# A change to a kernel

A Trainium2 kernel in Tile for eight cores. Each change is traced through the code before it is run; then its result is given, and at the end why.

## The inputs

From the reference program:

~~~python
D_MODEL = 2048
BATCH = 1
SEQ = 256
DEPTH = 1
N_MIXERS = 2
N_HEADS = 16
HEAD_DIM = D_MODEL // N_HEADS
MOBA_BLOCK = 256
MOBA_TOPK = 3
Q_CHUNK = 64
CONV_WIDTH = 31
N_GROUPS = 4
EXPERTS_PER_GROUP = 8
TOP_K_EXPERTS = 2
D_EXPERT = D_MODEL // 4
LN_EPS = 1e-5
NEG_INF = -1e30
DEEPNORM_ALPHA = (2.0 * DEPTH) ** 0.25
DEEPNORM_BETA = (8.0 * DEPTH) ** -0.25
N_ATTN_LAYERS = (DEPTH + N_MIXERS - 1) // N_MIXERS
N_CONV_LAYERS = DEPTH // N_MIXERS
kernel_name = "hybrid_moba_conformer_hmoe_deepnorm"
_drawn_inputs = setup_float32
def setup_float32(seed: int = 0) -> dict:
    key = jax.random.key(0)
    ks = jax.random.split(key, 24)
    D, F, G, E = D_MODEL, D_EXPERT, N_GROUPS, EXPERTS_PER_GROUP
    f32 = jnp.float32
    nrm = lambda k, shape, s: jax.random.normal(k, shape, f32) * s
    ones_n = lambda k, shape: 1.0 + 0.02 * jax.random.normal(k, shape, f32)
    qkv_scale = jnp.concatenate([jnp.ones((2 * D,), f32), jnp.full((D,), DEEPNORM_BETA, f32)])
    return {
        "x": jax.random.normal(ks[0], (BATCH, SEQ, D), f32),
        "attn_w_qkv": nrm(ks[1], (N_ATTN_LAYERS, D, 3 * D), D ** -0.5) * qkv_scale,
        "attn_w_o": nrm(ks[2], (N_ATTN_LAYERS, D, D), DEEPNORM_BETA * D ** -0.5),
        "conv_w_pw1": nrm(ks[3], (N_CONV_LAYERS, D, 2 * D), D ** -0.5),
        "conv_b_pw1": nrm(ks[4], (N_CONV_LAYERS, 2 * D), 0.02),
        "conv_w_dw": nrm(ks[5], (N_CONV_LAYERS, CONV_WIDTH, D), CONV_WIDTH ** -0.5),
        "conv_b_dw": nrm(ks[6], (N_CONV_LAYERS, D), 0.02),
        "conv_ln_g": ones_n(ks[7], (N_CONV_LAYERS, D)),
        "conv_ln_b": nrm(ks[8], (N_CONV_LAYERS, D), 0.02),
        "conv_w_pw2": nrm(ks[9], (N_CONV_LAYERS, D, D), DEEPNORM_BETA * D ** -0.5),
        "mix_ln_g": ones_n(ks[10], (DEPTH, D)),
        "mix_ln_b": nrm(ks[11], (DEPTH, D), 0.02),
        "moe_w_grp": nrm(ks[12], (DEPTH, D, G), D ** -0.5),
        "moe_b_grp": nrm(ks[13], (DEPTH, G), 0.01),
        "moe_w_rt": nrm(ks[14], (DEPTH, D, G, E), D ** -0.5),
        "moe_b_rt": nrm(ks[15], (DEPTH, G, E), 0.01),
        "moe_w_gate": nrm(ks[16], (DEPTH, G, E, D, F), D ** -0.5),
        "moe_w_up": nrm(ks[17], (DEPTH, G, E, D, F), D ** -0.5),
        "moe_w_down": nrm(ks[18], (DEPTH, G, E, F, D), DEEPNORM_BETA * F ** -0.5),
        "ffn_ln_g": ones_n(ks[19], (DEPTH, D)),
        "ffn_ln_b": nrm(ks[20], (DEPTH, D), 0.02),
    }
def setup_float32(seed=0):
    import zlib
    import numpy as np
    out = dict(_drawn_inputs(seed))
    spreads = {}
    factors = {'moe_b_grp': 25.932, 'moe_b_rt': 29.125, 'ffn_ln_g': 8.497, 'ffn_ln_b': 8.367}
    for name, (base, spread) in spreads.items():
        noise = np.random.default_rng([zlib.crc32(name.encode()), seed]).standard_normal(out[name].shape)
        drawn = base * np.exp(spread * noise) if base else spread * noise
        out[name] = __import__('jax').numpy.asarray(drawn.astype(out[name].dtype))
    for name, factor in factors.items():
        out[name] = (out[name] * factor).astype(out[name].dtype)
    return out
def setup_inputs():
    return {k: jnp.asarray(v).astype(jnp.bfloat16) for k, v in setup_float32(0).items()}
~~~

## The kernel

This version passes the check below. Parts that the changes do not touch are left out, as marked.

~~~python
import math
import numpy as np
from concourse import bass, mybir
from concourse.libnrt import PhysicalAddress
from concourse.masks import make_identity
from concourse.replica_groups import get_dma_mask_from_physical, logical_to_physical_core_id
BF = mybir.dt.bfloat16
F32 = mybir.dt.float32
ALU = mybir.AluOpType
ACT = mybir.ActivationFunctionType
AX = mybir.AxisListType
P = 128
D = 2048
KC = D // P
NH = 16
HD = 128
FE = 512
NE = 4
CAP = 64
LIM = 64
OVC = 192
OVH = OVC // 2
NBLK = 4
ALPHA = 2.0 ** 0.25
EPS = 1e-5
SCALE = HD ** -0.5
RG = [list(range(8))]
def input_shard_spec():
    return {
        "attn_w_o": (None, "core_a", ("core_b", "hbm")),
        "moe_w_gate": (None, ("core_a", "core_b"), "hbm", None, None),
        "moe_w_up": (None, ("core_a", "core_b"), "hbm", None, None),
        "moe_w_down": (None, ("core_a", "core_b"), "hbm", None, None),
    }
def _table():
    tab = np.zeros((8, P, 16), np.float32)
    for r in range(8):
        tab[r, :, 2] = 16.0 * r
        tab[r, :, 4 + r // 2] = 1.0
        tab[r, :, 8 + r % 2] = 1.0
    return tab
def _key_bias():
    import ml_dtypes
    kb = np.zeros((8, 3, 2, 256), ml_dtypes.bfloat16)
    for r in range(8):
        for h in range(2):
            left = np.float32(2.0 ** (-8.0 * (2 * r + h + 1) / NH)) * np.arange(256, dtype=np.float32)
            for i in range(3):
                kb[r, i, h] = left.astype(ml_dtypes.bfloat16)
                left = left - kb[r, i, h].astype(np.float32)
    return kb.reshape(8, 3, 512)
class Throttle:
    def __init__(self, tc, depth):
        self.tc, self.depth, self.hist = tc, depth, []
    def __call__(self, inst):
        if len(self.hist) >= self.depth:
            self.tc.add_manual_dep(
                inst.ins, self.hist[-self.depth].ins.name,
                mybir.DependencyInfo(mybir.DependencyClass.Sync, mybir.DependencyReason.DATA),
                reason="bounded queue depth",
            )
        self.hist.append(inst)
        return inst
def kernel(tc, ins, outs):
    nc = tc.nc
    KB = 1024
    V, A, G, T, SP = nc.vector, nc.scalar, nc.gpsimd, nc.tensor, nc.sync
# ... lines 68 to 74 left out
    down_d = ins["moe_w_down"][0, 0]
# ... lines 76 to 85 left out
    ):
        thr = Throttle(tc, 3)
        def ptile(shape, dt, name, tag, bufs):
            return ps.tile(shape, dt, name=name, tag=tag, bufs=bufs)
        xs = big.tile([P, 2, D], BF, name="xs", offset=96 * KB)
        wq = big.tile([P, KC, 256], BF, name="wq", offset=104 * KB)
        wk = big.tile([P, KC, 256], BF, name="wk", offset=112 * KB)
        wv = big.tile([P, KC, 256], BF, name="wv", offset=120 * KB)
        xT = big.tile([P, KC, 256], BF, name="xT", offset=128 * KB)
        oT_all = big.tile([P, 2, 4, 256], BF, name="oT_all", offset=136 * KB)
        ysend = big.tile([P, 2, 256], BF, name="ysend", offset=140 * KB)
        yrecv = big.tile([P, 2, 256], BF, name="yrecv", offset=141 * KB)
        wo = big.tile([P, 8, 512], BF, name="wo", offset=144 * KB)
        z_all = big.tile([P, 8, 334], F32, name="z_all", offset=152 * KB)
        zn = big.tile([P, 2, D], BF, name="zn", offset=163 * KB)
        x_v = x.rearrange("(c p) d -> p c d", p=P)
        pct = sm.tile([P, 16], F32, name="pct")
        kb = big.tile([3, 512], BF, name="kb", offset=64 * KB)
        xc = sm.tile([P, 2, 256], BF, name="xc")
        w36l = sm.tile([P, 4, 36], BF, name="w36l")
        gbl = sm.tile([P, 4, 2], BF, name="gbl")
        bcol = sm.tile([36, 1], BF, name="bcol")
        gbc = sm.tile([KC, 2, P], BF, name="gbc")
        lnv = big.tile([NBLK, 4, 512], BF, name="lnv", offset=70 * KB)
        def ld(dst, src):
            return SP.dma_start(out=dst, in_=src)
        def wsrc(base, hh):
            return wqkv[:, bass.ds(sp_pid * 256 + base, 256)].rearrange("(k p) f -> p k f", p=P)[:, 8 * hh:8 * hh + 8, :]
# ... lines 114 to 132 left out
        for i in range(2):
            col = (sp_pid // 4) * 256 if i == 0 else 256 - (sp_pid // 4) * 256
            ld(wo[:, :, 256 * i:256 * i + 256], wo_d[:, bass.ds(col, 256)].rearrange("(h p) f -> p h f", p=P))
        LNV = ("mix_ln_g", "mix_ln_b", "ffn_ln_g", "ffn_ln_b")
        def ld_lnv(i):
            ld(lnv[:, i, :], ins[LNV[i]][0].rearrange("(b c) -> b c", c=512))
        gu = []
        def load_gu(e):
            t_ = big.tile([P, 2, KC, FE], BF, name=f"gu{e}", offset=(0, 32, 64, 96)[e] * KB)
            gu.append(t_)
            for i, w in enumerate((gate_d, up_d)):
                wv_ = w[e].rearrange("(k p) f -> p k f", p=P)
                for q in range(4):
                    if e == 0 and i == 0:
                        ld_lnv(q)
                    thr(SP.dma_start(out=t_[:, i, 4 * q:4 * q + 4, :], in_=wv_[:, 4 * q:4 * q + 4, :]))
        load_gu(0)
        load_gu(1)
        warm = big.tile([P, 256], BF, name="warm", offset=65 * KB)
        V.memset(warm[:], 0.0)
        V.tensor_copy(out=warm[:, 0:1], in_=warm[:, bass.ds(v_pid // 2, 1)])
        identb = sm.tile([P, P], BF, name="identb")
        make_identity(nc, identb[:])
        onesb = sm.tile([P, P], BF, name="onesb")
        G.memset(onesb[:], 1.0)
        cmask = big.tile([P, P], BF, name="cmask", offset=65 * KB + 512)
        G.memset(cmask[:], 0.0)
        G.affine_select(out=cmask[:], in_=cmask[:], compare_op=ALU.is_ge, fill=-1e30, base=0,
                        pattern=[[-1, P]], channel_multiplier=1)
        utri = sm.tile([P, P], BF, name="utri")
        G.affine_select(out=utri[:], in_=onesb[:], compare_op=ALU.is_gt, fill=0.0, base=0,
                        pattern=[[1, P]], channel_multiplier=-1)
        identf = sm.tile([P, P], F32, name="identf")
        make_identity(nc, identf[:])
        iota_s = sm.tile([P, 8, CAP], F32, name="iota_s")
        G.iota(iota_s[:], pattern=[[0, 8], [1, CAP]], base=0, channel_multiplier=0,
               allow_small_or_imprecise_dtypes=True)
        iota_q = sm.tile([P, 16], F32, name="iota_q")
        G.iota(iota_q[:], pattern=[[-1, 16]], base=0, channel_multiplier=1,
               allow_small_or_imprecise_dtypes=True)
        halfc = sm.tile([P, 2], F32, name="halfc")
        G.memset(halfc[:], -0.5)
        I32 = mybir.dt.int32
        dif = big.tile([P, 2, P], I32, name="dif", offset=68 * KB)
        G.iota(dif[:, 0], pattern=[[1, P]], base=P, channel_multiplier=-1)
        V.tensor_scalar(out=dif[:, 1], in0=dif[:, 0], scalar1=15, scalar2=None, op0=ALU.bitwise_and)
        V.tensor_scalar(out=dif[:, 0], in0=dif[:, 0], scalar1=31, scalar2=None, op0=ALU.bitwise_and)
        blk = sm.tile([P, P], F32, name="blk")
        V.tensor_scalar(out=blk[:], in0=dif[:, 0], scalar1=0, scalar2=1.0 / D, op0=ALU.is_equal, op1=ALU.mult)
        sel = sm.tile([P, 2, 32], BF, name="sel")
        V.memset(sel[:], 0.0)
        for c in range(2):
            V.tensor_scalar(out=sel[:, c, :].rearrange("p (q c) -> p q c", c=2)[:, :, c], in0=dif[:, 1, 0:16], scalar1=0, scalar2=None, op0=ALU.is_equal)
        blkrow = sm.tile([NBLK, P], BF, name="blkrow")
        G.affine_select(out=blkrow[:], in_=onesb[0:NBLK, :], compare_op=ALU.is_ge, fill=0.0, base=0,
                        pattern=[[1, P]], channel_multiplier=-32)
        G.affine_select(out=blkrow[:], in_=blkrow[:], compare_op=ALU.is_ge, fill=0.0, base=31,
                        pattern=[[-1, P]], channel_multiplier=32)
        selT = sm.tile([P, 2, 32], BF, name="selT")
        V.memset(selT[:], 0.0)
        for c in range(2):
            V.tensor_scalar(out=selT[:, c, :].rearrange("p (q c) -> p q c", c=2)[:, :, c], in0=iota_q[:], scalar1=pct[:, 2:3], scalar2=None,
                            op0=ALU.is_equal)
        with tc.manual_schedule(engines={mybir.EngineType.PE}):
            pwarm = ptile([P, 256], F32, "pwarm", "sc", 2)
# ... lines 198 to 200 left out
            for c in range(2):
                for hh in range(2):
                    pt = ptile([P, 8, P], BF, f"pt{c}{hh}", "mm" if c else "tp", 4 if c else 2)
                    for k in range(8):
                        T.transpose(out=pt[:, k, :], in_=xs[:, c, (8 * hh + k) * P:(8 * hh + k + 1) * P], identity=identb[:])
                    ev[hh](out=xT[:, 8 * hh:8 * hh + 8, c * P:(c + 1) * P], in_=pt[:])
            qkT = big.tile([P, 4, 256], BF, name="qkT", offset=74 * KB)
            for i, w in enumerate((wq, wk)):
                for h in range(2):
                    pq = ptile([P, 256], F32, f"pq{i}{h}", "mm", 4)
                    for k in range(KC):
                        T.matmul(out=pq[:], lhsT=w[:, k, h * HD:(h + 1) * HD], rhs=xT[:, k, :], start=k == 0, stop=k == KC - 1)
                    if i == 0:
                        A.activation(out=qkT[:, h, :], in_=pq[:], func=ACT.Copy, scale=SCALE)
                    else:
                        V.tensor_copy(out=qkT[:, 2 + h, :], in_=pq[:])
            prs = {}
            for h in range(2):
                for c in range(2):
                    nk = P * (c + 1)
                    psc = ptile([P, 256], F32, f"sc{h}{c}", "mm" if h else "sc", 4 if h else 2)
                    T.matmul(out=psc[:, :nk], lhsT=onesb[0:3, :], rhs=kb[:, 256 * h:256 * h + nk], start=True, stop=False)
                    T.matmul(out=psc[:, P * c:nk], lhsT=identb[:], rhs=cmask[:], start=False, stop=False)
                    T.matmul(out=psc[:, :nk], lhsT=qkT[:, h, c * P:(c + 1) * P], rhs=qkT[:, 2 + h, :nk], start=False, stop=True)
                    nmx = sm.tile([P, 1], F32, name=f"nmx{h}{c}", tag="nmx", bufs=4)
                    V.tensor_reduce(out=nmx[:], in_=psc[:, :nk], axis=AX.X, op=ALU.max, negate=True)
                    pr = big.tile([P, 256], BF, name=f"pr{h}{c}", offset=66 * KB + 512 * (2 * h + c))
                    sme = sm.tile([P, 1], F32, name=f"sme{h}{c}", tag="sme", bufs=4)
                    A.activation(out=pr[:, :nk], in_=psc[:, :nk], func=ACT.Exp, bias=nmx[:], accum_out=sme[:])
                    rc = sm.tile([P, 1], F32, name=f"rc{h}{c}", tag="rc", bufs=4)
                    V.reciprocal(out=rc[:], in_=sme[:])
                    V.tensor_scalar(out=pr[:, :nk], in0=pr[:, :nk], scalar1=rc[:], scalar2=None, op0=ALU.mult)
                    prs[h, c] = pr
            vs = big.tile([P, 2, 256], BF, name="vs", offset=76 * KB)
            oT = big.tile([P, 2, 256], BF, name="oT", offset=77 * KB)
            pTs = []
            for c in range(2):
                pv = ptile([P, 256], F32, f"pv{c}", "mm", 4)
                for k in range(KC):
                    T.matmul(out=pv[:], lhsT=xT[:, k, c * P:(c + 1) * P], rhs=wv[:, k, :], start=k == 0, stop=k == KC - 1)
                ev[c](out=vs[:, c, :], in_=pv[:])
                if c == 1:
                    break
                for h in range(2):
# ... lines 245 to 247 left out
                    pT = big.tile([P, 3, P], BF, name=f"pT{h}", offset=78 * KB + 768 * h)
                    ev[1 - h](out=pT[:], in_=ptp[:])
                    pTs.append(pT)
            for h in range(2):
                po = ptile([P, 2, P], F32, f"po{h}", "mm", 4)
                for i, (qc, kc) in enumerate(((0, 0), (1, 0), (1, 1))):
                    T.matmul(out=po[:, qc, :], lhsT=vs[:, kc, h * HD:(h + 1) * HD], rhs=pTs[h][:, i, :],
                             start=kc == 0, stop=kc == qc)
                ev[h](out=oT[:, h, :], in_=po[:].rearrange("p c t -> p (c t)"))
        xTo = big.tile([P, 2, 256], BF, name="xTo", offset=80 * KB)
        V.tensor_copy(out=xTo[:], in_=xT[:, bass.ds((v_pid % 4) * 4 + (v_pid // 4) * 2, 2), :])
        pay = sm.tile([P, 334], F32, name="pay")
        payf = pay[:, 256:332].rearrange("p (c s) -> p c s", c=2)
        G.memset(pay[:, 332:334], 0.0)
        gb32 = sm.tile([P, 4, 2], F32, name="gb32")
        w36f = sm.tile([P, 4, 36], F32, name="w36f")
        for i in range(2):
            half = bass.ds((v_pid // 4) * 2 if i == 0 else 2 - (v_pid // 4) * 2, 2)
            V.tensor_copy(out=gb32[:, 2 * i:2 * i + 2], in_=gbl[:, half])
            V.tensor_copy(out=w36f[:, 2 * i:2 * i + 2], in_=w36l[:, half])
        gW = sm.tile([P, 4, 36], F32, name="gW")
        for c in range(4):
            V.tensor_scalar(out=gW[:, c, :], in0=w36f[:, c, :], scalar1=gb32[:, c, 0:1], scalar2=None, op0=ALU.mult)
        gbT = sm.tile([P, 2, KC], F32, name="gbT")
        lnb = sm.tile([P, 4, 512], BF, name="lnb")
        load_gu(2)
        load_gu(3)
        zf = sm.tile([P, 2, 256], F32, name="zf")
        def keep_warm(name, src, n):
            pw = ptile([P, 512], F32, name, "sc", 2)
            for _ in range(n):
                T.matmul(out=pw[:], lhsT=src[:, 0:P], rhs=src, start=True, stop=True)
        with (
            tc.collective(replica_groups=RG, shared_outs=[oT_all[:], yrecv[:], z_all[:]], sems=5) as cc,
            tc.manual_schedule(engines={mybir.EngineType.PE}),
        ):
# ... lines 284 to 299 left out
            V.tensor_copy(out=xc[:], in_=pxc[:])
            p36 = ptile([36, 2], F32, "p36", "mm", 4)
            for c in range(2):
                T.matmul(out=p36[:], lhsT=w36f[:, c, :], rhs=gb32[:, c, :], start=c == 0, stop=c == 1)
            V.tensor_copy(out=pay[0:36, 332:333], in_=p36[:, 0:1])
            V.scalar_tensor_tensor(out=pay[0:36, 333:334], in0=bcol[:], scalar=0.125, in1=p36[:, 1:2], op0=ALU.mult, op1=ALU.add)
            pg = ptile([P, 2, KC], BF, "pg", "tp", 2)
            for i in range(2):
                T.transpose(out=pg[:, i, :], in_=gbc[:, i, :], identity=identb[:KC, :KC])
            V.tensor_copy(out=gbT[:], in_=pg[:])
            for i in range(4):
                pl = ptile([P, 512], F32, f"pl{i}", "mm", 4)
                T.matmul(out=pl[:], lhsT=blkrow[:], rhs=lnv[:, i, :], start=True, stop=True)
                A.copy(out=lnb[:, i, :], in_=pl[:])
            keep_warm("pwarm1", lnb[:, 3, :], 10)
            zT = big.tile([P, 4, 256], F32, name="zT", offset=163 * KB)
            yo = big.tile([P, 2, 256], F32, name="yo", offset=167 * KB)
            pys = [ptile([P, 512], F32, f"py{c}", "mm", 4) for c in range(2)]
            for c in range(2):
                for h in range(2):
# ... lines 320 to 322 left out
                A.copy(out=ysend[:, c, :], in_=pys[c][:, 256:512])
                V.scalar_tensor_tensor(out=zf[:, c, :], in0=xc[:, c, :], scalar=ALPHA, in1=pys[c][:, 0:256], op0=ALU.mult, op1=ALU.add)
                A.copy(out=yo[:, c, :], in_=pys[c][:, 256:512])
            for c in range(2):
                pz = ptile([P, 4, P], F32, f"pz{c}", "mm", 4)
                for j in range(4):
                    src = zf[:, c, j * P:(j + 1) * P] if j < 2 else yo[:, c, (j - 2) * P:(j - 1) * P]
                    T.transpose(out=pz[:, j, :], in_=src, identity=identf[:])
                V.tensor_copy(out=zT[:, :, c * P:(c + 1) * P], in_=pz[:])
            for c in range(2):
                plg = ptile([P, 36], F32, f"plg{c}", "mm", 4)
                for j in range(4):
                    T.matmul(out=plg[:], lhsT=zT[:, j, c * P:(c + 1) * P], rhs=gW[:, j, :], start=j == 0, stop=j == 3)
                V.tensor_copy(out=payf[:, c, 0:36], in_=plg[:])
            z1 = sm.tile([P, 2, 256], F32, name="z1")
            sq = sm.tile([P, 2, 256], F32, name="sq")
            for arm in tc.SwitchCoreId([mybir.EngineType.Pool], n=128):
                rank = arm.logical % 8
                dst = logical_to_physical_core_id(arm.logical - rank + (rank + 4) % 8)
                to = PhysicalAddress.from_phys(dst)
                mask = get_dma_mask_from_physical(arm.pa.phys, dst)
                for c in range(2):
                    cc.remote_dma(yrecv[:, c, :], ysend[:, c, :], remote_sem=cc.sems[2 + c], pid=to.pnc,
                                  routing_id=to.rid, dma_engine_mask=mask)
            for c in range(2):
                cc.wait_inc(cc.sems[2 + c], 8, acquire=[yrecv[:, c, :]])
                V.scalar_tensor_tensor(out=z1[:, c, :], in0=yrecv[:, c, :], scalar=1.0, in1=zf[:, c, :], op0=ALU.mult, op1=ALU.add,
                                       accum_out=payf[:, c, 36:37])
                A.activation(out=sq[:, c, :], in_=z1[:, c, :], func=ACT.Square, accum_out=payf[:, c, 37:38])
                V.tensor_copy(out=pay[:, c * 128:(c + 1) * 128].bitcast(BF), in_=z1[:, c, :])
            inc = cc.remote_dma_broadcast_einops(z_all[:], pay[:], remote_sem=cc.sems[4], repeat="R p f -> S p R f")
            cc.wait_inc(cc.sems[4], inc, acquire=[z_all[:]])
            ss = sm.tile([36, 2], F32, name="ss")
            V.tensor_reduce(out=ss[:], in_=z_all[0:36, :, 332:334].rearrange("p r s -> p s r"), axis=AX.X, op=ALU.add)
            SC = ptile([P, 2, 36], F32, "SC", "mm", 4)
            for i in range(2):
                T.matmul(out=SC[:, i, :], lhsT=ss[:, i:i + 1].to_broadcast([36, P]), rhs=identf[0:36, 0:36], start=True, stop=True)
            zw = z_all[:].rearrange("p r f -> p (r f)")[:, 0:256].bitcast(BF)
            keep_warm("pwarm2", zw, 12)
        tot = sm.tile([P, 2, 38], F32, name="tot")
        for c in range(2):
            V.tensor_reduce(out=tot[:, c, :],
                            in_=z_all[:, :, 256 + 38 * c:256 + 38 * (c + 1)].rearrange("p r s -> p s r"),
                            axis=AX.X, op=ALU.add)
        nmu = sm.tile([P, 2], F32, name="nmu")
        V.tensor_scalar(out=nmu[:], in0=tot[:, :, 36], scalar1=-1.0 / D, scalar2=None, op0=ALU.mult)
        nmu2 = sm.tile([P, 2], F32, name="nmu2")
        V.tensor_tensor(out=nmu2[:], in0=nmu[:], in1=nmu[:], op=ALU.mult)
        var = sm.tile([P, 2], F32, name="var")
        V.scalar_tensor_tensor(out=var[:], in0=tot[:, :, 37], scalar=1.0 / D, in1=nmu2[:], op0=ALU.mult, op1=ALU.subtract)
        V.tensor_scalar(out=var[:], in0=var[:], scalar1=0.0, scalar2=EPS, op0=ALU.max, op1=ALU.add)
        rstd = sm.tile([P, 2], F32, name="rstd")
        G.tensor_tensor(out=rstd[:], in0=var[:], in1=halfc[:], op=ALU.pow)
        L = sm.tile([P, 2, 36], F32, name="L")
        for c in range(2):
            V.scalar_tensor_tensor(out=L[:, c, :], in0=SC[:, 0, :], scalar=nmu[:, c:c + 1], in1=tot[:, c, 0:36],
                                   op0=ALU.mult, op1=ALU.add)
        for c in range(2):
            V.scalar_tensor_tensor(out=L[:, c, :], in0=L[:, c, :], scalar=rstd[:, c:c + 1], in1=SC[:, 1, :],
                                   op0=ALU.mult, op1=ALU.add)
        nmr = sm.tile([P, 2], F32, name="nmr")
        G.tensor_tensor(out=nmr[:], in0=nmu[:], in1=rstd[:], op=ALU.mult)
        for c in range(2):
            zo = zn[:, c, :].rearrange("p (k a f) -> p a k f", k=4, a=2)
            zi = z_all[:, :, c * 128:(c + 1) * 128].bitcast(BF).rearrange("p (a k) f -> p a k f", a=2)
            if c == 0:
                A.activation(out=zo, in_=zi, func=ACT.Identity, scale=rstd[:, 0:1], bias=nmr[:, 0:1])
            else:
                G.tensor_scalar(out=zo, in0=zi, scalar1=nmu[:, 1:2], scalar2=rstd[:, 1:2], op0=ALU.add, op1=ALU.mult)
        gm = sm.tile([P, 2], F32, name="gm")
        V.tensor_reduce(out=gm[:], in_=L[:, :, 0:4], axis=AX.X, op=ALU.max)
        e8 = sm.tile([P, 2, 8], F32, name="e8")
        V.tensor_copy(out=e8[:], in_=L[:, :, bass.ds((v_pid // 2) * 8 + 4, 8)])
        own1 = sm.tile([P, 2], F32, name="own1")
        V.tensor_tensor(out=own1[:], in0=L[:, :, bass.ds(v_pid // 2, 1)].rearrange("p c o -> p (c o)"), in1=gm[:], op=ALU.is_ge)
        m8 = sm.tile([P, 2, 8], F32, name="m8")
        for c in range(2):
            V.max(out=m8[:, c, :], in_=e8[:, c, :])
        e4 = sm.tile([P, 2, 4], F32, name="e4")
        V.tensor_copy(out=e4[:], in_=e8[:, :, bass.ds((v_pid % 2) * 4, 4)])
        maskb = sm.tile([P, 2, 4], BF, name="maskb")
        for c in range(2):
            V.tensor_scalar(out=maskb[:, c, :], in0=e4[:, c, :], scalar1=m8[:, c, 1:2], scalar2=own1[:, c:c + 1],
                            op0=ALU.is_ge, op1=ALU.mult)
        ppos = ptile([P, 2, 4], F32, "ppos", "mm", 4)
        T.matmul(out=ppos[:, 0, :], lhsT=utri[:], rhs=maskb[:, 0, :], start=True, stop=True)
        T.matmul(out=ppos[:, 1, :], lhsT=onesb[:], rhs=maskb[:, 0, :], start=True, stop=False)
        T.matmul(out=ppos[:, 1, :], lhsT=utri[:], rhs=maskb[:, 1, :], start=False, stop=True)
        pos = sm.tile([P, 2, 4], F32, name="pos")
        V.tensor_scalar(out=pos[:], in0=maskb[:], scalar1=-1000.0, scalar2=1000.0, op0=ALU.mult, op1=ALU.add)
        V.tensor_tensor(out=pos[:], in0=ppos[:], in1=pos[:], op=ALU.add)
        pov = sm.tile([P, 2, 4], F32, name="pov")
        G.tensor_scalar(out=pov[:], in0=pos[:], scalar1=-float(LIM), scalar2=None, op0=ALU.add)
        if LIM < CAP:
            far = sm.tile([P, 2, 4], F32, name="far")
            V.tensor_scalar(out=far[:], in0=pos[:], scalar1=float(LIM), scalar2=1000.0, op0=ALU.is_ge, op1=ALU.mult)
            V.tensor_tensor(out=pos[:], in0=pos[:], in1=far[:], op=ALU.add)
        Pm = sm.tile([P, 2, NE * CAP], BF, name="Pm")
        for c in range(2):
            V.tensor_tensor(out=Pm[:, c, :].rearrange("p (e s) -> p e s", e=NE), in0=iota_s[:, 0:4],
                            in1=pos[:, c, :].unsqueeze(2).to_broadcast([P, 4, CAP]), op=ALU.is_equal)
        xgT = big.tile([P, KC, NE * CAP], BF, name="xgT", offset=128 * KB)
        for k in range(KC):
            px = ptile([P, NE * CAP], F32, f"px{k}", "mm", 4)
            for c in range(2):
                T.matmul(out=px[:], lhsT=zn[:, c, k * P:(k + 1) * P], rhs=Pm[:, c, :], start=c == 0, stop=c == 1)
            if k % 2 == 0:
                V.tensor_scalar(out=xgT[:, k, :], in0=px[:], scalar1=gbT[:, 0, k:k + 1], scalar2=gbT[:, 1, k:k + 1],
                                op0=ALU.mult, op1=ALU.add)
            else:
                A.activation(out=xgT[:, k, :], in_=px[:], func=ACT.Identity, scale=gbT[:, 0, k:k + 1], bias=gbT[:, 1, k:k + 1])
        y_ov = big.tile([P, 2, D], BF, name="y_ov", offset=152 * KB)
        gsh = sm.tile([P, 2, 4], F32, name="gsh")
        V.tensor_tensor(out=gsh[:], in0=L[:, :, 0:4], in1=gm[:].unsqueeze(2).to_broadcast([P, 2, 4]), op=ALU.subtract)
        A.activation(out=gsh[:], in_=gsh[:], func=ACT.Exp)
        gs = sm.tile([P, 2], F32, name="gs")
        V.tensor_reduce(out=gs[:], in_=gsh[:], axis=AX.X, op=ALU.add)
        d8 = sm.tile([P, 2, 2], F32, name="d8")
        V.tensor_tensor(out=d8[:], in0=m8[:, :, 0:2], in1=m8[:, :, 0:1].to_broadcast([P, 2, 2]), op=ALU.subtract)
        A.activation(out=d8[:], in_=d8[:], func=ACT.Exp)
        es = sm.tile([P, 2], F32, name="es")
        V.tensor_reduce(out=es[:], in_=d8[:], axis=AX.X, op=ALU.add)
        V.tensor_tensor(out=es[:], in0=es[:], in1=gs[:], op=ALU.mult)
        V.reciprocal(out=es[:], in_=es[:])
        ex4 = sm.tile([P, 2, 4], F32, name="ex4")
        V.tensor_tensor(out=ex4[:], in0=e4[:], in1=m8[:, :, 0:1].to_broadcast([P, 2, 4]), op=ALU.subtract)
        A.activation(out=ex4[:], in_=ex4[:], func=ACT.Exp)
        comb = sm.tile([P, 2, 4], F32, name="comb")
        for c in range(2):
            V.scalar_tensor_tensor(out=comb[:, c, :], in0=ex4[:, c, :], scalar=es[:, c:c + 1], in1=maskb[:, c, :],
                                   op0=ALU.mult, op1=ALU.mult)
        Pc = sm.tile([P, 2, NE * CAP], BF, name="Pc")
        G.tensor_tensor(out=Pc[:].rearrange("p c (e s) -> p (c e) s", e=NE),
                        in0=Pm[:].rearrange("p c (e s) -> p (c e) s", e=NE),
                        in1=comb[:].rearrange("p c e -> p (c e)").unsqueeze(2).to_broadcast([P, 8, CAP]), op=ALU.mult)
        G.memset(y_ov[:], 0.0)
        pcnt = ptile([P, 4], F32, "pcnt", "mm", 4)
        for c in range(2):
            T.matmul(out=pcnt[:], lhsT=onesb[:], rhs=maskb[:, c, :], start=c == 0, stop=c == 1)
        cntm = sm.tile([P, 1], F32, name="cntm")
        V.tensor_reduce(out=cntm[:], in_=pcnt[:], axis=AX.X, op=ALU.max)
        cnti = sm.tile([P, 1], mybir.dt.int32, name="cnti")
        V.tensor_copy(out=cnti[:], in_=cntm[:])
        PT = sm.tile([P, 2, 256], BF, name="PT")
        for pr_ in range(2):
            pp = ptile([P, 2, P], BF, f"pp{pr_}", "tp", 2)
            for c in range(2):
                T.transpose(out=pp[:, c, :], in_=Pc[:, c, pr_ * P:(pr_ + 1) * P], identity=identb[:])
            V.tensor_copy(out=PT[:, pr_, :], in_=pp[:].rearrange("p c t -> p (c t)"))
        pres = ptile([P, 512], F32, "pres", "mm", 4)
        for b in range(NBLK):
            for c in range(2):
                T.matmul(out=pres[32 * b:32 * b + 32, :], lhsT=selT[:, c, :], rhs=zn[:, c, 512 * b:512 * b + 512],
                         start=c == 0, stop=c == 1, tile_position=(0, 32 * b))
        ax = sm.tile([P, 512], F32, name="ax")
        V.scalar_tensor_tensor(out=ax[:], in0=pres[:], scalar=ALPHA, in1=lnb[:, 0, :], op0=ALU.mult, op1=ALU.mult)
        V.scalar_tensor_tensor(out=ax[:], in0=lnb[:, 1, :], scalar=ALPHA, in1=ax[:], op0=ALU.mult, op1=ALU.add)
        def overflow():
            cv = nc.values_load(cnti[0:1, 0:1], min_val=0, max_val=256)
            with tc.If(cv > LIM):
                B0 = 136 * KB
                iov = big.tile([P, OVC], BF, name="iov", offset=B0 + 15 * KB + 512)
                G.iota(iov[:], pattern=[[1, OVC]], base=0, channel_multiplier=0, allow_small_or_imprecise_dtypes=True)
                with tc.For_i(0, NE, 1) as e:
                    pc_e = sm.tile([P, 2, 2], F32, name="pc_e")
                    V.tensor_copy(out=pc_e[:, 0, :], in_=pov[:, :, bass.ds(e, 1)].rearrange("p c o -> p (c o)"))
                    V.tensor_copy(out=pc_e[:, 1, :], in_=comb[:, :, bass.ds(e, 1)].rearrange("p c o -> p (c o)"))
                    Pov = big.tile([P, 2, 192], BF, name="Pov", offset=160 * KB)
                    Pco = big.tile([P, 2, 192], BF, name="Pco", offset=160 * KB + 768)
                    for c in range(2):
                        V.tensor_scalar(out=Pov[:, c, :OVC], in0=iov[:], scalar1=pc_e[:, 0, c:c + 1], scalar2=None, op0=ALU.is_equal)
                        V.tensor_scalar(out=Pco[:, c, :OVC], in0=Pov[:, c, :OVC], scalar1=pc_e[:, 1, c:c + 1], scalar2=None, op0=ALU.mult)
                    xgo = big.tile([P, KC, OVC], BF, name=f"xgo", offset=B0)
                    for k in range(KC):
                        px = ptile([P, OVC], F32, f"pxo{k}", "mm", 4)
                        for c in range(2):
                            T.matmul(out=px[:], lhsT=zn[:, c, k * P:(k + 1) * P], rhs=Pov[:, c, :OVC], start=c == 0, stop=c == 1)
                        V.tensor_scalar(out=xgo[:, k, :], in0=px[:], scalar1=gbT[:, 0, k:k + 1], scalar2=gbT[:, 1, k:k + 1],
                                        op0=ALU.mult, op1=ALU.add)
                    PTo = big.tile([OVH, 2, 256], BF, name=f"PTo", offset=161 * KB + 512)
                    for s2 in range(2):
                        ppo = ptile([OVH, 2, P], BF, f"ppo{s2}", "tp", 2)
                        for c in range(2):
                            T.transpose(out=ppo[:, c, :], in_=Pco[:, c, OVH * s2:OVH * s2 + OVH], identity=identb[:])
                        V.tensor_copy(out=PTo[:, s2, :], in_=ppo[:].rearrange("p c t -> p (c t)"))
                    hov = big.tile([P, 4, OVC], BF, name=f"hov", offset=B0 + 14 * KB)
                    for j in range(4):
                        gj = big.tile([P, 2, KC, P], BF, name=f"gj{j}", offset=B0 + 6 * KB)
                        pj = []
                        for i, w in enumerate((gate_d, up_d)):
                            G.dma_start(out=gj[:, i], in_=w[bass.ds(e, 1)][:, :, j * P:(j + 1) * P].rearrange("o (k p) f -> p (o k) f", p=P))
                            pg_ = ptile([P, OVC], F32, f"pgo{j}{i}", "mm", 4)
                            for k in range(KC):
                                T.matmul(out=pg_[:], lhsT=gj[:, i, k, :], rhs=xgo[:, k, :], start=k == 0, stop=k == KC - 1)
                            pj.append(pg_)
                        A.activation(out=hov[:, j, :], in_=pj[0][:], func=ACT.Silu)
                        V.tensor_tensor(out=hov[:, j, :], in0=hov[:, j, :], in1=pj[1][:], op=ALU.mult)
                    for b in range(NBLK):
                        db = big.tile([P, 4, 512], BF, name=f"db{b}", offset=B0 + 6 * KB)
                        G.dma_start(out=db[:], in_=down_d[bass.ds(e, 1)][:, :, 512 * b:512 * b + 512].rearrange("o (j p) d -> p (o j) d", p=P))
                        yo = big.tile([OVH, 2, 512], BF, name=f"yo{b}", offset=B0 + 10 * KB)
                        for s2 in range(2):
                            pyo = ptile([OVH, 512], F32, f"pyo{b}{s2}", "mm", 4)
                            for j in range(4):
                                T.matmul(out=pyo[:], lhsT=hov[:, j, OVH * s2:OVH * s2 + OVH], rhs=db[:, j, :], start=j == 0, stop=j == 3)
                            V.tensor_copy(out=yo[:, s2, :], in_=pyo[:])
                        for c in range(2):
                            pto = ptile([P, 512], F32, f"pto{b}{c}", "mm", 4)
                            for s2 in range(2):
                                T.matmul(out=pto[:], lhsT=PTo[:, s2, c * P:(c + 1) * P], rhs=yo[:, s2, :], start=s2 == 0, stop=s2 == 1)
                            yv = y_ov[:, c, 512 * b:512 * b + 512]
                            V.tensor_tensor(out=yv, in0=yv, in1=pto[:], op=ALU.add)
        hT = []
        for e in range(NE):
            if e == NE - 1:
                overflow()
            h_ = sm.tile([P, 4, CAP], BF, name=f"hT{e}")
            hT.append(h_)
            pgu = []
            for i in range(2):
                pp = ptile([P, 4, CAP], F32, f"pgu{e}{i}", "mm", 4)
                pgu.append(pp)
                for j in range(4):
                    for k in range(KC):
                        T.matmul(out=pp[:, j, :], lhsT=gu[e][:, i, k, j * P:(j + 1) * P],
                                 rhs=xgT[:, k, e * CAP:(e + 1) * CAP], start=k == 0, stop=k == KC - 1)
            sg = sm.tile([P, 4, CAP], F32, name=f"sg{e}", tag="sg", bufs=2)
            A.activation(out=sg[:], in_=pgu[0][:], func=ACT.Silu)
            V.tensor_tensor(out=h_[:], in0=sg[:], in1=pgu[1][:], op=ALU.mult)
        PARTS = ((0, 0, 512), (1, 0, 512), (2, 0, 512), (3, 0, 256), (3, 256, 256))
        NP = len(PARTS)
        recv = [big.tile([P, 2, w], BF, name=f"recv{n}", offset=(136 + 2 * b) * KB + 4 * c0)
                for n, (b, c0, w) in enumerate(PARTS)]
        every = big.tile([P, 2, 8, 256], BF, name="every", offset=144 * KB)
        G.memset(every[:], 0.0)
        z2 = big.tile([P, 512], F32, name="z2", offset=167 * KB)
        st2 = sm.tile([P, 4], F32, name="st2")
        G.memset(st2[:, 0:3], 0.0)
        G.memset(st2[:, 3:4], EPS * D / 3)
        ob = sm.tile([P, 512], BF, name="ob")
        with (
            tc.collective(replica_groups=RG, shared_outs=[r[:] for r in recv] + [every[:]], sems=NP + 2) as cc,
            tc.manual_schedule(engines={mybir.EngineType.PE, mybir.EngineType.DVE, mybir.EngineType.Activation}),
        ):
            incs, dws = {}, []
            for n, (b, c0, w) in enumerate(PARTS):
                dw = big.tile([P, NE, 4, w], BF, name=f"dw{n}", offset=16 * b * KB + 32 * c0)
# ... lines 570 to 572 left out
                for e in range(0, NE, step):
                    src = down_d[e:e + step][:, :, col:col + w].rearrange("e (j p) d -> p (e j) d", p=P)
                    thr(SP.dma_start(out=dw[:, e:e + step].rearrange("p e j d -> p (e j) d"), in_=src))
            prs2 = {}
# ... lines 577 to 581 left out
            ysbs = [big.tile([P, 2, w], BF, name=f"ysb{n}", offset=(128 + 2 * (n % 2)) * KB) for n, (b, c0, w) in enumerate(PARTS)]
            pts = {}
            def down(n, pr_):
                b, c0, w = PARTS[n]
                pyd = ptile([P, w], F32, f"pyd{n}{pr_}", "mm", 4)
                for j in range(4):
                    for i in range(2):
                        e = 2 * pr_ + i
                        T.matmul(out=pyd[64 * i:64 * i + 64, :], lhsT=hT[e][:, j, :], rhs=dws[n][:, e, j, :],
                                 start=j == 0, stop=j == 3, tile_position=(0, 64 * i))
                ev[1 - pr_](out=ysbs[n][:, pr_, :], in_=pyd[:])
            def base(n):
                b, c0, w = PARTS[n]
                for c in range(2):
                    pts[n, c] = ptile([P, w], F32, f"pt_{n}{c}", "sc", 2)
                    T.matmul(out=pts[n, c][:], lhsT=identb[:], rhs=y_ov[:, c, 512 * b + c0:512 * b + c0 + w], start=True, stop=False)
            def comb_(n, pr_):
                for c in range(2):
                    T.matmul(out=pts[n, c][:], lhsT=PT[:, pr_, c * P:(c + 1) * P], rhs=ysbs[n][:, pr_, :],
                             start=False, stop=pr_ == 1)
            def send(n):
                b, c0, w = PARTS[n]
                ys = big.tile([P, 2, w], BF, name=f"ys{n}", offset=(132 + 2 * (n % 2)) * KB)
                for c in range(2):
                    ev[c](out=ys[:, c, :], in_=pts[n, c][:])
                incs[n] = cc.remote_dma_broadcast_einops(recv[n][:], ys[:], remote_sem=cc.sems[n],
                                                         rearrange="R (S q) c d -> S (R q) c d", sizes={"q": 16})
            def reduce(n):
                b, c0, w = PARTS[n]
                cc.wait_inc(cc.sems[n], incs[n], acquire=[recv[n][:]])
                early = n == NP - 1
                prs_ = [prs2[0], prs2[1]] if early else [ptile([P, w], F32, f"pr2{n}", "mm", 4)]
                for pr2 in prs_:
                    for c in range(2):
# ... lines 616 to 621 left out
                sq2 = big.tile([P, 512], F32, name=f"sq2{n}", offset=(163 + 2 * (n % 2)) * KB)
                if early:
                    V.tensor_scalar(out=zr, in0=pr2[rows, :], scalar1=1.0, scalar2=0.0, op0=ALU.mult, op1=ALU.add,
                                    accum_out=st2[rows, k:k + 1])
                    A.activation(out=sq2[rows, 0:w], in_=prs_[1][rows, :], func=ACT.Square, accum_out=st2[rows, k + 1:k + 2])
                else:
                    V.scalar_tensor_tensor(out=zr, in0=pr2[rows, :], scalar=1.0, in1=ax[rows, c0:c0 + w], op0=ALU.mult,
                                           op1=ALU.add, accum_out=st2[rows, k:k + 1])
                    A.activation(out=sq2[rows, 0:w], in_=zr, func=ACT.Square, accum_out=st2[rows, k + 1:k + 2])
            def contribute(n):
                down(n, 0)
                down(n, 1)
                base(n)
                comb_(n, 0)
                comb_(n, 1)
                send(n)
# ... lines 638 to 656 left out
            reduce(4)
            pst = ptile([P, 2], F32, "pst", "mm", 4)
            T.matmul(out=pst[:], lhsT=blk[:], rhs=st2[:, 0:2], start=True, stop=False)
            T.matmul(out=pst[:], lhsT=blk[:], rhs=st2[:, 2:4], start=False, stop=True)
            m2 = sm.tile([P, 1], F32, name="m2")
            V.tensor_scalar(out=m2[:], in0=pst[:, 0:1], scalar1=pst[:, 0:1], scalar2=None, op0=ALU.mult)
            var2 = sm.tile([P, 1], F32, name="var2")
            V.tensor_scalar(out=var2[:], in0=pst[:, 1:2], scalar1=m2[:], scalar2=EPS, op0=ALU.subtract, op1=ALU.max)
            rstd2 = sm.tile([P, 1], F32, name="rstd2")
# ... lines 666 to 670 left out
            for cols in halves:
                V.scalar_tensor_tensor(out=ob[:, cols], in0=z2[:, cols], scalar=rstd2[:], in1=lnb[:, 3, cols],
                                       op0=ALU.mult, op1=ALU.add)
            for arm in tc.SwitchCoreId([mybir.EngineType.Pool], n=128):
                rank = arm.logical % 8
# ... lines 676 to 687 left out
            for i in range(2):
                for b in range(NBLK):
                    SP.dma_start(out=ov[i, b], in_=every[32 * b:32 * b + 32, i, :, :])
~~~

## The check

Each version is built for the chip and then run in the instruction-level simulator with its race detector on. The run must end, and the outputs must be finite and agree with the reference within bounds. A version can fail by a data race, a semaphore race, a deadlock, NaN or inf, wrong values, a read of memory that it has not written, or a refusal by the build. The simulator fills memory that was never written with NaN and refuses most reads of bytes that still belong to an earlier tile. Tile gives a tile its slot at its first write; tiles of one tag take their slots in the order in which the code first writes them, while other ready work may be reordered; a deadlock over slots is found when the kernel is built.

## Change 1, to the kernel above

~~~diff
--- before.py
+++ after.py
@@ -358,7 +358,7 @@
             for i in range(2):
                 T.matmul(out=SC[:, i, :], lhsT=ss[:, i:i + 1].to_broadcast([36, P]), rhs=identf[0:36, 0:36], start=True, stop=True)
             zw = z_all[:].rearrange("p r f -> p (r f)")[:, 0:256].bitcast(BF)
-            keep_warm("pwarm2", zw, 12)
+            keep_warm("pwarm2", zw, 8)
         tot = sm.tile([P, 2, 38], F32, name="tot")
         for c in range(2):
             V.tensor_reduce(out=tot[:, c, :],
@@ -483,54 +483,59 @@
                 B0 = 136 * KB
                 iov = big.tile([P, OVC], BF, name="iov", offset=B0 + 15 * KB + 512)
                 G.iota(iov[:], pattern=[[1, OVC]], base=0, channel_multiplier=0, allow_small_or_imprecise_dtypes=True)
+                znk = big.tile([P, 2, P], BF, name="znk", offset=161 * KB + 512)
+                gbk = sm.tile([P, 2], F32, name="gbk")
+                Pov = big.tile([P, 2, OVC], BF, name="Pov", offset=160 * KB)
+                Pco = big.tile([P, 2, OVC], BF, name="Pco", offset=160 * KB + 768)
+                xgo = big.tile([P, KC, OVC], BF, name="xgo", offset=B0)
+                PTo = big.tile([OVH, 2, 256], BF, name="PTo", offset=162 * KB)
+                hov = big.tile([P, 4, OVC], BF, name="hov", offset=B0 + 14 * KB)
+                gj = big.tile([P, 2, KC, P], BF, name="gj", offset=B0 + 6 * KB)
+                db = big.tile([P, 4, 512], BF, name="db", offset=B0 + 6 * KB)
+                yov = big.tile([OVH, 2, 512], BF, name="yov", offset=B0 + 10 * KB)
+                pc_e = sm.tile([P, 2, 2], F32, name="pc_e")
                 with tc.For_i(0, NE, 1) as e:
-                    pc_e = sm.tile([P, 2, 2], F32, name="pc_e")
                     V.tensor_copy(out=pc_e[:, 0, :], in_=pov[:, :, bass.ds(e, 1)].rearrange("p c o -> p (c o)"))
                     V.tensor_copy(out=pc_e[:, 1, :], in_=comb[:, :, bass.ds(e, 1)].rearrange("p c o -> p (c o)"))
-                    Pov = big.tile([P, 2, 192], BF, name="Pov", offset=160 * KB)
-                    Pco = big.tile([P, 2, 192], BF, name="Pco", offset=160 * KB + 768)
                     for c in range(2):
-                        V.tensor_scalar(out=Pov[:, c, :OVC], in0=iov[:], scalar1=pc_e[:, 0, c:c + 1], scalar2=None, op0=ALU.is_equal)
-                        V.tensor_scalar(out=Pco[:, c, :OVC], in0=Pov[:, c, :OVC], scalar1=pc_e[:, 1, c:c + 1], scalar2=None, op0=ALU.mult)
-                    xgo = big.tile([P, KC, OVC], BF, name=f"xgo", offset=B0)
-                    for k in range(KC):
-                        px = ptile([P, OVC], F32, f"pxo{k}", "mm", 4)
-                        for c in range(2):
-                            T.matmul(out=px[:], lhsT=zn[:, c, k * P:(k + 1) * P], rhs=Pov[:, c, :OVC], start=c == 0, stop=c == 1)
-                        V.tensor_scalar(out=xgo[:, k, :], in0=px[:], scalar1=gbT[:, 0, k:k + 1], scalar2=gbT[:, 1, k:k + 1],
-                                        op0=ALU.mult, op1=ALU.add)
-                    PTo = big.tile([OVH, 2, 256], BF, name=f"PTo", offset=161 * KB + 512)
+                        V.tensor_scalar(out=Pov[:, c, :], in0=iov[:], scalar1=pc_e[:, 0, c:c + 1], scalar2=None, op0=ALU.is_equal)
+                        V.tensor_scalar(out=Pco[:, c, :], in0=Pov[:, c, :], scalar1=pc_e[:, 1, c:c + 1], scalar2=None, op0=ALU.mult)
                     for s2 in range(2):
                         ppo = ptile([OVH, 2, P], BF, f"ppo{s2}", "tp", 2)
                         for c in range(2):
                             T.transpose(out=ppo[:, c, :], in_=Pco[:, c, OVH * s2:OVH * s2 + OVH], identity=identb[:])
                         V.tensor_copy(out=PTo[:, s2, :], in_=ppo[:].rearrange("p c t -> p (c t)"))
-                    hov = big.tile([P, 4, OVC], BF, name=f"hov", offset=B0 + 14 * KB)
-                    for j in range(4):
-                        gj = big.tile([P, 2, KC, P], BF, name=f"gj{j}", offset=B0 + 6 * KB)
+                    with tc.For_i(0, KC, 1) as k:
+                        V.tensor_copy(out=znk[:], in_=zn[:, :, bass.ds(k * P, P)])
+                        V.tensor_copy(out=gbk[:], in_=gbT[:, :, bass.ds(k, 1)].rearrange("p i o -> p (i o)"))
+                        px = ptile([P, OVC], F32, "pxo", "mm", 4)
+                        for c in range(2):
+                            T.matmul(out=px[:], lhsT=znk[:, c, :], rhs=Pov[:, c, :], start=c == 0, stop=c == 1)
+                        V.tensor_scalar(out=xgo[:, bass.ds(k, 1), :].rearrange("p o s -> p (o s)"), in0=px[:], scalar1=gbk[:, 0:1],
+                                        scalar2=gbk[:, 1:2], op0=ALU.mult, op1=ALU.add)
+                    with tc.For_i(0, 4, 1) as j:
                         pj = []
                         for i, w in enumerate((gate_d, up_d)):
-                            G.dma_start(out=gj[:, i], in_=w[bass.ds(e, 1)][:, :, j * P:(j + 1) * P].rearrange("o (k p) f -> p (o k) f", p=P))
-                            pg_ = ptile([P, OVC], F32, f"pgo{j}{i}", "mm", 4)
+                            G.dma_start(out=gj[:, i], in_=w[bass.ds(e, 1)][:, :, bass.ds(j * P, P)].rearrange("o (k p) f -> p (o k) f", p=P))
+                            pg_ = ptile([P, OVC], F32, f"pgo{i}", "mm", 4)
                             for k in range(KC):
                                 T.matmul(out=pg_[:], lhsT=gj[:, i, k, :], rhs=xgo[:, k, :], start=k == 0, stop=k == KC - 1)
                             pj.append(pg_)
-                        A.activation(out=hov[:, j, :], in_=pj[0][:], func=ACT.Silu)
-                        V.tensor_tensor(out=hov[:, j, :], in0=hov[:, j, :], in1=pj[1][:], op=ALU.mult)
-                    for b in range(NBLK):
-                        db = big.tile([P, 4, 512], BF, name=f"db{b}", offset=B0 + 6 * KB)
-                        G.dma_start(out=db[:], in_=down_d[bass.ds(e, 1)][:, :, 512 * b:512 * b + 512].rearrange("o (j p) d -> p (o j) d", p=P))
-                        yo = big.tile([OVH, 2, 512], BF, name=f"yo{b}", offset=B0 + 10 * KB)
+                        hj = hov[:, bass.ds(j, 1), :].rearrange("p o s -> p (o s)")
+                        A.activation(out=hj, in_=pj[0][:], func=ACT.Silu)
+                        V.tensor_tensor(out=hj, in0=hj, in1=pj[1][:], op=ALU.mult)
+                    with tc.For_i(0, NBLK, 1) as b:
+                        G.dma_start(out=db[:], in_=down_d[bass.ds(e, 1)][:, :, bass.ds(b * 512, 512)].rearrange("o (j p) d -> p (o j) d", p=P))
                         for s2 in range(2):
-                            pyo = ptile([OVH, 512], F32, f"pyo{b}{s2}", "mm", 4)
+                            pyo = ptile([OVH, 512], F32, f"pyo{s2}", "mm", 4)
                             for j in range(4):
                                 T.matmul(out=pyo[:], lhsT=hov[:, j, OVH * s2:OVH * s2 + OVH], rhs=db[:, j, :], start=j == 0, stop=j == 3)
-                            V.tensor_copy(out=yo[:, s2, :], in_=pyo[:])
+                            V.tensor_copy(out=yov[:, s2, :], in_=pyo[:])
                         for c in range(2):
-                            pto = ptile([P, 512], F32, f"pto{b}{c}", "mm", 4)
+                            pto = ptile([P, 512], F32, f"pto{c}", "mm", 4)
                             for s2 in range(2):
-                                T.matmul(out=pto[:], lhsT=PTo[:, s2, c * P:(c + 1) * P], rhs=yo[:, s2, :], start=s2 == 0, stop=s2 == 1)
-                            yv = y_ov[:, c, 512 * b:512 * b + 512]
+                                T.matmul(out=pto[:], lhsT=PTo[:, s2, c * P:(c + 1) * P], rhs=yov[:, s2, :], start=s2 == 0, stop=s2 == 1)
+                            yv = y_ov[:, c, bass.ds(b * 512, 512)]
                             V.tensor_tensor(out=yv, in0=yv, in1=pto[:], op=ALU.add)
         hT = []
         for e in range(NE):
~~~

### Trace

1. The hunks in order.
 - `keep_warm("pwarm2", zw, 8)`: four fewer matmuls into one "sc" PSUM tile.
 - `overflow()`: `Pov`, `Pco`, `xgo`, `PTo`, `hov`, `gj`, `db`, `yov`, `pc_e` get their `tile()` calls before the expert loop. `znk` and `gbk` are new, and `PTo` moves from 161.5 KB to 162 KB.
 - The `PTo` transposes ("tp") now come before the `xgo` work.
 - The k, j and b loops become `tc.For_i`, with dynamic slices of `zn`, `gbT`, `xgo`, `hov`, the weights, `down_d` and `y_ov`; "mm" tags are unchanged.

2. Warm-up. `keep_warm` writes `pw` with `start=True, stop=True` on every trip, and no printed line reads `pw`. Eight writes instead of twelve leave no value and no count on `cc.sems` changed. The operand `zw` is still read after `cc.wait_inc(cc.sems[4], inc, acquire=[z_all[:]])`. Only PE warmth can change.

3. Byte map of the overflow area, in KB from each partition's start.
 - `xgo`: 16·192·2 = 6144 B, 136 to 142.
 - `gj`: 2·16·128·2 = 8192 B, 142 to 150.
 - `db`: 4·512·2 = 4096 B, 142 to 146. `yov`: 2048 B, 146 to 148.
 - `hov`: 1536 B, 150 to 151.5. `iov`: 384 B, 151.5 to 151.875.
 - `y_ov`: 152 to 160.
 - `Pov`: 768 B, 160 to 160.75. `Pco`: 160.75 to 161.5.
 - `znk`: 2·128·2 = 512 B, 161.5 to 162.
 - `PTo`: 1024 B, 162 to 163. `zn` starts at 163.
 The new tiles meet exactly and do not touch `zn` or `y_ov`. The only overlaps within the set are `gj` with `db` and `gj` with `yov`.

4. Does `PTo` at 162 to 163 meet a live tile? `z_all` is 8·334·4 = 10688 B from 152 KB, ending at 162.4375 KB. Its last printed reads are the `tot` reductions, the `zi` views that make `zn`, and `zw`; all are written before `overflow()`. `y_ov` already needs the same tile gone at 152 KB. Tile orders these reuses through the release of `z_all`, so the shifted address asks for nothing later.

5. Can `gj` and `db` share bytes now that both are named before the loop? In program order one expert trip writes and reads `gj` for j = 0..3, then writes `db` and `yov` for b = 0..3. No read of `gj` follows the first write of `db` within the trip, and no read of `db` precedes its own DMA.
 At e = 1, j = 0 the first touch of 142 to 150 KB is again the DMA into both halves of `gj`, before any matmul reads it. At e = 3 the pattern is the same. No value is carried round the loop in these bytes, and the default back edge drains and passes all-engine barriers, so the last `db` read of trip e precedes the `gj` write of trip e + 1.

6. Could the hoisting make a slot cycle? The slot is given at the first write, not at the `tile()` call: `gj` takes it in the j loop and `db` in the b loop that follows. All accessors of `gj` are written before the first write of `db`, so a release that depends on accessors has nothing of `db` behind it. A cycle would need the release of `gj` held until after the expert loop because its `tile()` call stands outside. No printed line decides where that release is put. This stays the main residual risk of a build deadlock, unproved.

7. Inner k loop by hand. At k = 0, `znk` receives `zn[:, :, 0:128]`, shape [128, 2, 128]; `gbk` receives `gbT[:, 0:2, 0]`. At k = 7 the column start is 896; at k = 15 it is 1920, ending at 2048. Each matmul has `lhsT` [128, 128], `rhs` [128, 192] and writes 192 fp32 = 768 B, inside one bank. The result goes to `xgo[:, k, :]`, with scale and shift at the same k as before. `gbk` is F32 [P, 2], giving [P, 1] scalars of one dtype. All 16 rows of `xgo` are written before the j loop reads them.
 Can trip k + 1 overwrite `znk` while a matmul still reads it? The back-edge barrier and Tile's tracked dependencies order the copy after it.

8. j loop. Starts are 0, 128, 256, 384 of FE = 512, so the last slice ends at 512. Inside, `for k in range(KC)` rebinds `k` to a Python integer, so the weight and `xgo` indices are static. The two accumulations `pgo0` and `pgo1` hold two of four "mm" slots, each with its own bank and its own `start`. `hj` is row j of `hov`; ScalarE writes it, then VectorE reads it with one PSUM input, `pj[1]`. The Trainium skill allows at most one PSUM tensor input for VectorE, and the rule is met. After j = 3 all four rows are written.

9. b loop. `bass.ds(b * 512, 512)` runs 0, 512, 1024, 1536 and ends at 2048 in both `down_d` and `y_ov`. The inner `for j in range(4)` is Python again, so `hov` and `db` have static slices. `pyo` is [96, 512] and `pto` [128, 512], each 2 KB, one bank. Both `s2` halves of `yov` are written before `pto` reads them. The add on `yv` has one SBUF and one PSUM input, and `y_ov` was cleared by `G.memset(y_ov[:], 0.0)`.

10. Transposes moved earlier. `PTo` needs only `Pco` and `identb`; `Pco` is written just before by two `tensor_scalar` instructions. Each "tp" tile is [96, 2, 128] BF, 512 B. Both `PTo` halves are written before the b loop reads them. `znk` no longer shares the old `PTo` bytes at 161.5 KB, so the moved write does not collide.

11. DMA legality. `G.dma_start` loads 2-byte weights into SBUF with partitions as dim 0, so no PSUM side and no partition step in a later dim. For `gj`, runs are 128 elements and 16·128 = 2048 runs per half; for `db`, 512 runs. On the GpSimd queue the skill warns of too many descriptors for the ring carveout; sizes per DMA equal those of the replaced lines, while the waits on `gj` and `db` separate successive transfers.

12. Weighing. No value, shape, bank or initialisation fault appears. The riskiest access is the `gj` write of the next expert over `db` bytes, ordered by the loop's back-edge barrier, with a fresh DMA before every read. The doubt left is slot release for overlapping tiles named outside the loop; if it went wrong, the build would report a deadlock. The forecast is a pass.

Verdict before the run: it passes the check (chance of passing: 62 in 100).

### Result

The version passed the check.

## Why change 1 passed

A near version deadlocked:

~~~text
concourse.bass_interp.DeadlockException: Deadlock detected!
Tile hj_2588 (needed by I-2540, BassTileLoopBlock from kernel.py::516) is waiting for a slot of tag 'offset=166400 bytes=384 bufs=1 align_bytes=32' of pool 'big' (bufs=1); live tiles on the bytes of that tag's free slots: PTo_2490.
If tiles on the same bytes must be live at the same time, give one of them other bytes, for example with offset= or a larger ring window.
Core 0, ins I-2591, BassTileLoopBlock from kernel.py::527 deadlocked waiting for instruction I-2590, InstTensorTensor from kernel.py::526 to complete in instruction I-2591
[cut]
~~~

From that version to this one:

~~~diff
--- before.py
+++ after.py
@@ -522,7 +522,7 @@
                                 T.matmul(out=pg_[:], lhsT=gj[:, i, k, :], rhs=xgo[:, k, :], start=k == 0, stop=k == KC - 1)
                             pj.append(pg_)
-                        hj = big.tile([P, OVC], BF, name="hj", offset=163 * KB - 512)
-                        A.activation(out=hj[:], in_=pj[0][:], func=ACT.Silu)
-                        V.tensor_tensor(out=hov[:, bass.ds(j, 1), :].rearrange("p o s -> p (o s)"), in0=hj[:], in1=pj[1][:], op=ALU.mult)
+                        hj = hov[:, bass.ds(j, 1), :].rearrange("p o s -> p (o s)")
+                        A.activation(out=hj, in_=pj[0][:], func=ACT.Silu)
+                        V.tensor_tensor(out=hj, in0=hj, in1=pj[1][:], op=ALU.mult)
                     with tc.For_i(0, NBLK, 1) as b:
                         G.dma_start(out=db[:], in_=down_d[bass.ds(e, 1)][:, :, bass.ds(b * 512, 512)].rearrange("o (j p) d -> p (o j) d", p=P))
~~~

The easiest place to break is scratch storage inside the j loop while `PTo` is live. `PTo` is written before that loop, by the copies that follow the transposes, and read by the `pto` matmuls in the b loop after it, so it cannot be released in between. Its bytes are 165888 to 166912 (`offset=162 * KB`, 1024 B).

The near version added `hj` at `163 * KB - 512`, which is 166400, with 192·2 = 384 B, ending at 166784: wholly inside `PTo`. The message says exactly this: `hj_2588`, needed by the loop block I-2540, waits for a slot on bytes where `PTo_2490` is live. The b loop block I-2591 waits for I-2590, the `InstTensorTensor` that reads `hj`. `PTo` cannot be released before the `pto` matmuls of that b loop have read it, which closes the cycle.

Here `hj = hov[:, bass.ds(j, 1), :]...` is a view of `hov`, 150 to 151.5 KB, so the loop asks for no slot over `PTo`. ScalarE writes the row and VectorE updates it in place.

`gj` and `db` do share bytes, but every `gj` use in a trip is written before `db` is first written. The rule, that tiles live at once need separate bytes, comes from the message.

On a chip. No chip run of this version is shown, and a pass in the simulator leaves that open.

The trace in hindsight. Step 3's byte map and step 8's `hj` as a row of `hov` decided it; step 6's doubt about slot release of `gj` and `db` is settled for the build by the pass.

Step 5, "the DMA into both halves of `gj`, before any matmul reads it", is false: half 0's 16 matmuls precede half 1's DMA in the code; each half is loaded before its own matmuls. Step 10, "`znk` no longer shares the old `PTo` bytes at 161.5 KB", is false: `znk` occupies 161.5 to 162, the first 512 B of the old `PTo`; the new `PTo` moved to 162.

Step 11's waits that "separate successive transfers" rested on a guess: the two DMAs of one j trip fill disjoint halves of `gj`, and no printed line makes the second wait for the first.

To carry over. When scratch tiles with fixed offsets are added inside a loop block, check each one's bytes against every tile written before the loop and read after it. A view into a tile that is already live needs no slot of its own.
